# A change to a kernel

A Trainium2 kernel in raw Bass. Each change is traced through the code before it is run; then its result is given, and at the end why.

## The inputs

From the reference program:

~~~python
D_MODEL = 1024
BATCH = 1
SEQ = 1024
DEPTH = 1
DEC_BATCH = 1
DEC_SEQ = 1024
PAST_LEN = 128
N_HEADS_A = 8
HEAD_DIM_A = 64
DILATED_CONFIGS = ((128, 1), (512, 4), (2048, 16))
N_HEADS_B = 8
Q_LORA_RANK = 256
KV_LORA_RANK = 128
QK_NOPE_DIM = 64
QK_ROPE_DIM = 32
V_HEAD_DIM = 64
WIDTH_A = N_HEADS_A * HEAD_DIM_A
WIDTH_B = N_HEADS_B * V_HEAD_DIM
MIX_WIDTH = WIDTH_A + WIDTH_B
IN_PROJ_WIDTH = 3 * WIDTH_A + Q_LORA_RANK + KV_LORA_RANK + QK_ROPE_DIM
D_FF = 2816
CONV_WIDTH = 3
ROPE_THETA = 10000.0
EPS = 1e-6
Q_BLOCK = 128
NEG = -1e30
kernel_name = "hymba_dilated_mla_convffn_encoder"
_drawn_inputs = setup_inputs
def setup_inputs(seed: int = 0) -> dict:
    key = jax.random.key(seed)
    ks = jax.random.split(key, 20)
    f32 = jnp.float32
    def w(k, shape, fan_in):
        return jax.random.normal(k, shape, f32) * (fan_in ** -0.5)
    def gain(k, shape):
        return 1.0 + 0.1 * jax.random.normal(k, shape, f32)
    return {
        "x_prompt": jax.random.normal(ks[0], (BATCH, SEQ, D_MODEL), f32),
        "x_sample": jax.random.normal(ks[1], (DEC_BATCH, DEC_SEQ, D_MODEL), f32),
        "g_attn": gain(ks[2], (DEPTH, D_MODEL)),
        "w_in": w(ks[3], (DEPTH, D_MODEL, IN_PROJ_WIDTH), D_MODEL),
        "g_q_lora": gain(ks[4], (DEPTH, Q_LORA_RANK)),
        "w_uq": w(ks[5], (DEPTH, Q_LORA_RANK, N_HEADS_B * (QK_NOPE_DIM + QK_ROPE_DIM)), Q_LORA_RANK),
        "g_kv_lora": gain(ks[6], (DEPTH, KV_LORA_RANK)),
        "w_ukv": w(ks[7], (DEPTH, KV_LORA_RANK, N_HEADS_B * (QK_NOPE_DIM + V_HEAD_DIM)), KV_LORA_RANK),
        "g_out_a": gain(ks[8], (DEPTH, WIDTH_A)),
        "g_out_b": gain(ks[9], (DEPTH, WIDTH_B)),
        "w_o": w(ks[10], (DEPTH, MIX_WIDTH, D_MODEL), MIX_WIDTH),
        "g_ffn": gain(ks[11], (DEPTH, D_MODEL)),
        "w_up": w(ks[12], (DEPTH, D_MODEL, 2 * D_FF), D_MODEL),
        "w_conv": w(ks[13], (DEPTH, CONV_WIDTH, 2 * D_FF), CONV_WIDTH),
        "b_conv": 0.02 * jax.random.normal(ks[14], (DEPTH, 2 * D_FF), f32),
        "w_down": w(ks[15], (DEPTH, D_FF, D_MODEL), D_FF),
        "g_final": gain(ks[16], (D_MODEL,)),
    }
def setup_inputs(seed=0):
    import zlib
    import numpy as np
    out = dict(_drawn_inputs(seed))
    spreads = {}
    factors = {'b_conv': 5.052}
    for name, (base, spread) in spreads.items():
        noise = np.random.default_rng([zlib.crc32(name.encode()), seed]).standard_normal(out[name].shape)
        drawn = base * np.exp(spread * noise) if base else spread * noise
        out[name] = __import__('jax').numpy.asarray(drawn.astype(out[name].dtype))
    for name, factor in factors.items():
        out[name] = (out[name] * factor).astype(out[name].dtype)
    return out
~~~

## The kernel

This version passes the check below. Parts that the changes do not touch are left out, as marked.

~~~python
from contextlib import ExitStack
import concourse.bass as bass
from concourse import mybir
ALU = mybir.AluOpType
ACT = mybir.ActivationFunctionType
AXX = mybir.AxisListType.X
F32 = mybir.dt.float32
F32R = mybir.dt.float32r
BF16 = mybir.dt.bfloat16
P = 128
N_SEQ = 2
S = 1024
# ... lines 13 to 15 left out
HEADS = 8
HA = 64
ROT = 32
HB = HA + ROT
WA = HEADS * HA
RQ, RKV = 256, 128
RC = RQ + RKV
F = 2816
NCH = F // (2 * P)
COL = 256
# ... lines 26 to 28 left out
SCALE_A = float(HA) ** -0.5
# ... lines 30 to 39 left out
B_BLOCKS = 2 * B_HALF
QK_BLOCKS = 4 * U_QK
V0 = B_BLOCKS + QK_BLOCKS
BLOCKS = V0 + NT
SLOTS = 6
SLOT_SEQ = BLOCKS // SLOTS * 16
ROPES = 2 + 2 * U_QK
C_LAST = 5
OPS_A, OPS_B = 8, 4
# ... lines 49 to 59 stand in the diff
            return nc.alloc_sbuf_tensor_at(name, shape, dt, offset=BASE + int(offset_kb * 1024))
        def scratch(name, shape):
            return nc.dram_tensor(name, shape, F32, kind="Internal").ap()
        def sem(name):
            return ctx.enter_context(nc.semaphore(name))
# ... lines 65 to 71 stand in the diff
        sd = place("sd", [P, 32], F32, 2.875)
        rs = place("rs", [P, 32], F32, 3.0)
        mx = place("mx", [P, 4], F32, 3.125)
# ... lines 75 to 80 stand in the diff
        wc_lo = place("wc_lo", [P, NK, COL + KV_COLS], F32R, R_Q + 13)
        W_AT = (R_Q, R_Q + 16, R_O, R_Q)
        w_hi = [place(f"w_hi{u}", [P, NK, COL], F32R, W_AT[u]) for u in range(U_QK)]
        w_lo = [place(f"w_lo{u}", [P, NK, COL], F32R, W_AT[u] + 8) for u in range(U_QK)]
        wv_hi = place("wv_hi", [P, NK, WA], F32R, R_Q + 16)
        wv_lo = place("wv_lo", [P, NK, WA], F32R, R_O)
        wst = place("wst", [P, NK, COL], F32, R_Q + 48)
        ct_hi = place("ct_hi", [P, 3, S], F32R, R_C)
        ct_lo = place("ct_lo", [P, 3, S], F32R, R_C + 12)
# ... lines 90 to 97 left out
        at_hi = place("at_hi", [P, NK, S], F32R, R_X)
        at_lo = place("at_lo", [P, NK, S], F32R, R_X + 32)
# ... lines 100 to 104 left out
        NUQ, NUKV = HEADS * HB, HEADS * 2 * HA
# ... lines 106 to 116 left out
        d_qn = scratch("d_qn", (2, HEADS * HA, S))
        d_qr = scratch("d_qr", (2, 2, HEADS * 16, S))
        d_kn = scratch("d_kn", (2, HEADS * HA, S))
# ... lines 120 to 125 left out
        ot = place("ot", [P, 2 * P], F32, R_X + 30)
        prob = [place(f"prob{i}", [P, S], F32, R_X + 8 + 4 * i) for i in range(2)]
# ... lines 128 to 132 left out
        v2_b = [place(f"v2b{i}", [P, NT, P], F32R, R_X + 4 * i) for i in range(2)]
# ... lines 134 to 136 left out
        wo_hi = [place(f"wo_hi{i}", [P, NK, COL], F32R, R_X + 32 + 16 * i) for i in range(2)]
        wo_lo = [place(f"wo_lo{i}", [P, NK, COL], F32R, R_X + 40 + 16 * i) for i in range(2)]
        wost = place("wost", [P, NK, COL], F32, R_REST)
        gout = place("gout", [P, D], F32, R_REST + 8)
        xn = [place(f"xn{i}", [P, D], F32, R_X + 16 + 4 * i) for i in range(2)]
        gffn = place("gffn", [P, D], F32, R_X + 24)
        junk2 = place("junk2", [P, D], BF16, R_X + 28)
        wu_hi = [place(f"wu_hi{b}", [P, NK, P], F32R, R_X + 8 * b) for b in range(4)]
        wu_lo = [place(f"wu_lo{b}", [P, NK, P], F32R, R_X + 8 * b + 4) for b in range(4)]
        wd_hi = [place(f"wd_hi{f}", [P, D], F32R, R_X + 32 + 8 * f) for f in range(2)]
        wd_lo = [place(f"wd_lo{f}", [P, D], F32R, R_X + 36 + 8 * f) for f in range(2)]
        h_hi = [place(f"h_hi{f}", [P, S], F32R, R_X + 48 + 8 * f) for f in range(2)]
        h_lo = [place(f"h_lo{f}", [P, S], F32R, R_X + 52 + 8 * f) for f in range(2)]
# ... lines 150 to 154 left out
        pair = [ctx.enter_context(nc.psum_tensor(f"pair{i}", [P, 2 * 512], F32)) for i in range(4)]
        def bank(i):
            return pair[i // 2][:, 512 * (i % 2):512 * (i % 2) + 512]
        s_phase, s_passed = sem("phase_ended"), sem("wait_passed")
        s_idn, s_const, s_eps = sem("identity_landed"), sem("constants_landed"), sem("eps_set")
        s_x = [sem(f"x_tile_landed{i}") for i in range(2)]
        s_inw, s_gin, s_wst, s_whi, s_wlo = sem("input_tables_landed"), sem("input_gain_landed"), sem("w_unit_landed"), sem("w_hi_split"), sem("w_lo_split")
        s_ss, s_std, s_rs, s_xn = sem("squares_summed"), sem("rms_ready"), sem("rrms_ready"), sem("tile_normalised")
        s_tr, s_ahi, s_alo = sem("tile_transposed"), sem("act_hi_split"), sem("act_lo_split")
        s_mm, s_eva, s_evd = sem("unit_product_ready"), sem("unit_evicted_by_act"), sem("unit_evicted_by_dve")
        s_css, s_cstd, s_crs, s_cn = sem("c_squares"), sem("c_rms"), sem("c_rrms"), sem("c_normalised")
        s_ctr, s_chi, s_clo, s_rot = sem("c_transposed"), sem("c_hi_split"), sem("c_lo_split"), sem("rotary_products")
        s_tab = sem("rotary_tables_landed")
        s_bw, s_bwh, s_bwl = sem("b_weights_landed"), sem("b_weights_hi"), sem("b_weights_lo")
        s_blk, s_bhi, s_blo = sem("block_product_ready"), sem("block_hi_in_slot"), sem("block_lo_in_slot")
        s_rm, s_rr = sem("block_rotary_products"), sem("block_rotated")
        s_sl = [sem(f"slot_written_out{i}") for i in range(SLOTS)]
        s_logc = sem("log_count_landed")
        s_opa = [sem(f"a_operands_landed{i}") for i in range(2)]
        s_opb = [sem(f"b_operands_landed{i}") for i in range(2)]
        s_va = [sem(f"a_values_landed{i}") for i in range(2)]
        s_vb = [sem(f"b_values_landed{i}") for i in range(2)]
# ... lines 177 to 183 stand in the diff
        s_cw = [sem(f"conv_taps_landed{b}") for b in range(4)]
        s_uhi, s_ulo = sem("mlp_w_hi_split"), sem("mlp_w_lo_split")
        s_up, s_ci, s_c0, s_cv = sem("up_ready"), sem("conv_middle"), sem("conv_left"), sem("conv_done")
        s_sg, s_h, s_hhi, s_hlo = sem("gate_silu"), sem("hidden_ready"), sem("hidden_hi"), sem("hidden_lo")
        s_dn, s_ya = sem("down_ready"), sem("down_added")
        s_uph, s_cih, s_th = sem("last_up_half_ready"), sem("conv_half_middle"), sem("conv_half_step")
        s_hp, s_hhip, s_hlop = sem("hidden_part_ready"), sem("hidden_part_hi"), sem("hidden_part_lo")
        s_warm, s_whp = sem("table_loaded"), sem("w_hi_half_split")
        s_gf, s_out = sem("final_gain_landed"), sem("output_written")
        block = ctx.enter_context(nc.Block())
# ... lines 194 to 205 left out
        @block.sync
        def _(sp):
            def begin(s, ph):
                await_(sp, s_phase, s * (PHASES * ENGINES) + (ph * ENGINES + ONE))
            w_in_v = w_in.rearrange("(k p) n -> p k n", p=P)
            w_o_v = w_o.rearrange("(k p) n -> p k n", p=P)
            w_up_v = w_up.rearrange("(k p) n -> p k n", p=P)
            x_v = x_seqs.rearrange("(t p) n -> t p n", p=P)
            out_v = out.rearrange("(t p) n -> t p n", p=P)
            def load_first(row):
                sp.dma_start(xt[0][:], x_v[row]).then_inc(s_x[0], 16)
                sp.dma_start(gin[:], g_attn.partition_broadcast(P)).then_inc(s_gin, 16)
            def load_input_weights(row):
                sp.dma_start(wst[:], w_in_v[:, :, 3 * WA:3 * WA + RQ]).then_inc(s_wst, 16)
                sp.dma_start(xt[1][:], x_v[row + 1]).then_inc(s_x[1], 16)
# ... lines 221 to 227 stand in the diff
                await_(sp, s_out, s * (16 * NT) + ONE)
                sp.dma_start(glora[:, 0:RQ], g_q.partition_broadcast(P)).then_inc(s_inw, 16)
                sp.dma_start(glora[:, RQ:RC], g_kv.partition_broadcast(P)).then_inc(s_inw, 16)
                def load_unit(u):
                    await_(sp, s_wlo, s * U_ALL + u)
                    sp.dma_start(wst[:], w_in_v[:, :, (u - U_C) * COL:(u - U_C + 1) * COL]).then_inc(s_wst, 16)
                for t in range(2, NT):
                    await_(sp, s_tr, s * (3 * NT) + t - 1)
# ... lines 236 to 244 left out
                for table, values in ((cos_tb, cos_bt), (sin_tb, sin_bt), (cos_ta, cos_at), (sin_ta, sin_at)):
                    sp.dma_start(table[:], values).then_inc(s_tab, 16)
                def blocks_written(n):
                    for i in range(n - SLOTS, n):
                        await_(sp, s_sl[i % SLOTS], s * SLOT_SEQ + 16 * (i // SLOTS + 1) + ONE)
                def load_a(h):
                    e, rows = h % 2, slice(h * 32, (h + 1) * 32)
                    for a in range(2):
                        for r in range(2):
                            to = slice(a * HA + r * 32, a * HA + (r + 1) * 32)
# ... lines 255 to 257 left out
                def load_b(h):
                    e, nope = h % 2, slice(h * HA, (h + 1) * HA)
                    sp.dma_start(qb[e][0:HA].bitcast(F32), d_qn[:, nope, :].rearrange("a p n -> p a n")).then_inc(s_opb[e], 16)
                    sp.dma_start(kb[e][0:HA].bitcast(F32), d_kn[:, nope, :].rearrange("a p n -> p a n")).then_inc(s_opb[e], 16)
                    for r in range(2):
                        to = slice(HA + r * 16, HA + (r + 1) * 16)
                        sp.dma_start(qb[e][to].bitcast(F32),
                                     d_qr[:, r, h * 16:(h + 1) * 16, :].rearrange("a p n -> p a n")).then_inc(s_opb[e], 16)
                def load_shared_keys(e):
                    sp.dma_start(kb[e][HA:HB].bitcast(F32), d_kr.rearrange("a p n -> p a n")).then_inc(s_opb[e], 16)
# ... lines 268 to 311 left out
                with sp.Fori(2, U_O) as j:
                    await_(sp, s_wlo, s * U_ALL + j + U_IN)
                    sp.dma_start(wost[:], w_o_v[:, :, bass.ds(j * COL, COL)]).then_inc(s_wst, 16)
                def slot_free(u):
                    await_(sp, s_ulo, s * (6 * NCH) + u - 2)
                def load_up(b, c, slot):
                    col = (b % 2) * F + (b // 2) * P
                    sp.dma_start(ust[slot][:].rearrange("p (k n) -> p k n", k=NK),
                                 w_up_v[:, :, bass.ds(c * (2 * P) + col, P)]).then_inc(s_ust[slot], 16)
                def load_taps(b, c):
                    sp.dma_start(cw[b][:], conv_wb[:, bass.ds(c * 16 + 4 * b, 4)]).then_inc(s_cw[b], 16)
                def load_down(f, c, slot):
                    sp.dma_start(ust[slot][:], w_down[bass.ds(c * (2 * P) + f * P, P), :]).then_inc(s_ust[slot], 16)
# ... lines 325 to 333 left out
                sp.dma_start(gfin[:], g_final.partition_broadcast(P)).then_inc(s_gf, 16)
                with sp.Fori(0, NCH - 1) as c:
# ... lines 336 to 347 left out
                    load_down(f, NCH - 1, (6 * NCH - 2 + f) % 3)
                await_(sp, s_up, (s * NCH + NCH) * 4)
                load_input_weights(s * (-NT) + NT)
                for t in range(NT):
                    await_(sp, s_xn, s * (4 * NT) + 3 * NT + t + 1)
                    sp.dma_start(out_v[s * NT + t], x1[:, t, :]).then_inc(s_out, 16)
                end(sp)
            sp.wait_ge(s_out, N_SEQ * 16 * NT + ONE)
            for t in range(2):
# ... lines 357 to 362 stand in the diff
                n = len(passes)
                for i, (lhs, rhs) in enumerate(passes):
                    mm = pe.matmul(dst, lhs, rhs, start=(i == 0), stop=(i == n - 1))
                return mm
            def transpose_tile(src, dst):
                for k in range(NK):
                    tr = pe.transpose(dst[:, k * P:(k + 1) * P], src[:, k * P:(k + 1) * P], idn[:])
                tr.then_inc(s_tr, 1)
            def unit(t, whi, wlo, n, dst, at_hi, at_lo):
# ... lines 372 to 378 left out
            with pe.Fori(0, N_SEQ) as s:
                def c_transposed(tc):
# ... lines 381 to 383 left out
                    for k in range(3):
                        tr = pe.transpose(bank(6)[:, k * P:(k + 1) * P], cr[tc % 2][:, k * P:(k + 1) * P], idn[:])
                    tr.then_inc(s_ctr, 1)
                pe.wait_ge(s_ya, s * (NCH * NT) + YA_CREDIT)
# ... lines 388 to 392 left out
                for t in range(NT):
# ... lines 394 to 398 left out
                    if t == 0:
                        for u, c in enumerate((slice(0, COL), slice(COL, COL + KV_COLS))):
# ... lines 401 to 406 left out
                            mm = product(bank(0)[:, c], passes)
                            if u == 0:
                                next_x(1)
                        mm.then_inc(s_mm, 1)
                    else:
                        unit(t, wc_hi, wc_lo, COL + KV_COLS, bank(t % 4), at_hi, at_lo)
# ... lines 413 to 416 left out
                def lora_block(i, hi, lo, chunks, ch, tok, stationary_weights=True):
# ... lines 418 to 424 left out
                    product(bank((i + 4) % SLOTS), passes).then_inc(s_blk, 1)
# ... lines 426 to 428 left out
                for hf in range(2):
# ... lines 430 to 442 left out
                    for t in range(4):
                        tr = pe.transpose(bank((i + 10 + 4) % SLOTS)[0:ROT, t * P:(t + 1) * P], krot[:, 4 * hf + t, :], idn[:])
                    tr.then_inc(s_blk, 1)
                    for t in range(4):
                        at = (4 * hf + t) * P
                        lora_block(i + 11 + t, *ukv, slice(WA, 2 * WA), slice(at, at + P), False)
# ... lines 449 to 458 left out
                                           (w_lo[u][:, k, ch], at_hi[:, k, tok])]
                            product(pair[2 + (g + 1) % 2][:, r * HALF:(r + 1) * HALF], passes).then_inc(s_blk, 1)
                pe.wait_ge(s_wlo, s * U_ALL + U_IN)
                for t in range(NT):
                    tok = slice(t * P, (t + 1) * P)
                    in_slot(V0 + t - 3 if t >= 4 else B_BLOCKS)
                    passes = []
                    for k in range(NK):
# ... lines 467 to 473 stand in the diff
                def passes_b(e, q, k):
                    return [(qb[e][0:HB, 0, q], kb[e][0:HB, 0, k]), (qb[e][0:HB, 0, q], kb[e][0:HB, 1, k]),
                            (qb[e][0:HB, 1, q], kb[e][0:HB, 0, k])]
                def operands_a(e, h):
                    pe.wait_ge(s_opa[e], (s * (HEADS // 2) + h + 1) * (16 * OPS_A))
                def operands_b(e, h):
                    pe.wait_ge(s_opb[e], s * (16 * (HEADS // 2 * OPS_B + 1)) + (h + 1) * (16 * OPS_B) + 16)
                mixer_a = (passes_a, v2_a, operands_a, s_va)
                mixer_b = (passes_b, v2_b, operands_b, s_vb)
                def scores(mixer, e, t):
                    q = slice(t * P, (t + 1) * P)
                    for half in range(2):
                        k = slice(half * 512, half * 512 + 512)
                        mm = product(pair[t % 2][:, k], mixer[0](e, q, k))
                    mm.then_inc(s_sc, 1)
                def pv(mixer, e, n, h, g, half):
                    if half != 1:
                        pe.wait_ge(s_ptlo, n * 16 + 4 * g + 4 + LO_CREDIT)
                        if g == 0:
                            pe.wait_ge(mixer[3][e], (s * (HEADS // 2) + h + 1) * 16)
                        pe.wait_ge(s_ot, n * 4 + (g + ONE))
                    keys = range(NT) if half is None else range(half * NT // 2, (half + 1) * NT // 2)
                    v2 = mixer[1]
                    for k in keys:
                        pe.matmul(bank(6)[:, 0:2 * P], v2[e][:, k, :], pt_hi[g % 2][:, k, :],
                                  start=(k == 0), stop=False)
                        mm = pe.matmul(bank(6)[:, 0:2 * P], v2[e][:, k, :], pt_lo[g % 2][:, k, :],
                                       start=False, stop=(k == NT - 1))
                    if half != 0:
                        mm.then_inc(s_pv, 1)
                def osum(n, g):
# ... lines 505 to 513 stand in the diff
                        pe.wait_ge(s_ptlo, n * 16 + 2 * t + hb - 1 + LO_CREDIT)
                        for k in range(4):
                            c = (4 * hb + k) * P
                            tr = pe.transpose(bank(4 + hb)[:, k * P:(k + 1) * P], prob[t % 2][:, c:c + P], idn[:])
                        tr.then_inc(s_pt, 1)
                    if t + 3 < NT or nxt:
                        pe.wait_ge(s_pr, n * 8 + t + 2)
                    if t + 3 < NT:
                        scores(mixer, e, t + 3)
# ... lines 523 to 526 left out
                def body(mixer, nxt, e, n, h, h_next):
                    for off, t, a in BODY:
# ... lines 529 to 532 left out
                        if a is not None and (a < 3 or nxt):
                            osum(n, a)
# ... lines 535 to 552 left out
                with pe.Fori(0, HEADS // 2 - 1) as j:
# ... lines 554 to 557 left out
                with pe.Fori(0, HEADS // 2 - 1) as j:
# ... lines 559 to 562 left out
                osum(b0 + (HEADS - 1), 3)
# ... lines 564 to 571 left out
                def up(b, c, first, last=False):
# ... lines 573 to 580 left out
                    mm = up_half(b, 0)
                    if b == 3 and last:
                        mm.then_inc(s_uph, 1)
# ... lines 584 to 589 left out
                def wo_input(t):
                    pe.wait_ge(s_xn, s * (4 * NT) + NT + t + 1)
                    if t == 1:
                        pe.wait_ge(s_mid, s * (8 * HEADS) + (8 * HEADS + ONE))
# ... lines 594 to 597 left out
                for u in range(U_O):
                    pe.wait_ge(s_wlo, s * U_ALL + U_IN + u + 1)
                    for t in range(NT):
# ... lines 601 to 604 left out
                        pe.wait_ge(s_evd, s * EV_SEQ + u * NT + t - 3 + EV_CREDIT)
                        unit(t, wo_hi[u % 2], wo_lo[u % 2], COL, bank(t % 4), at2_hi, at2_lo)
# ... lines 607 to 611 left out
                pe.wait_ge(s_evd, s * EV_SEQ + U_O * NT - 2 + EV_CREDIT)
# ... lines 613 to 618 left out
                def down(c, tail):
# ... lines 620 to 623 left out
                    for t in range(NT):
                        if t == (PART // P if tail else 0):
                            pe.wait_ge(s_hlo, (s * NCH + c) * 2 + (2 + ONE))
                        tok = slice(t * P, (t + 1) * P)
                        pe.wait_ge(s_ya, (s * NCH + c) * NT + t - 1 + YA_CREDIT)
                        for half in range(2):
                            col = slice(half * 512, half * 512 + 512)
                            passes = []
                            for f in range(2):
                                passes += [(h_hi[f][:, tok], wd_hi[f][:, col]), (h_hi[f][:, tok], wd_lo[f][:, col]),
                                           (h_lo[f][:, tok], wd_hi[f][:, col])]
                            mm = product(pair[2 + t % 2][:, col], passes)
                        mm.then_inc(s_dn, 1)
# ... lines 637 to 643 left out
                with pe.Fori(1, NCH - 1) as c:
# ... lines 645 to 648 left out
        @block.scalar
        def _(act):
            def squares(src, n_cols, junk_buf, col, done, j0=0):
                act.activation(junk_buf[:, j0:j0 + n_cols], src, ACT.Square, accum_out=ss[:, col:col + 1]).then_inc(done, 1)
            def rms(col, n, n_cols, done, inc=True):
                op = act.activation(sd[:, col:col + n], ss[:, col:col + n], ACT.Sqrt, bias=eps[:, 0:1], scale=1.0 / n_cols)
# ... lines 655 to 674 left out
            with act.Fori(0, N_SEQ) as s:
# ... lines 676 to 681 left out
                def c_hi(tc):
                    act.wait_ge(s_ctr, s * NT + tc + 1)
                    act.copy(ct_hi[:, :, tc * P:(tc + 1) * P],
                             bank(6)[:, 0:3 * P].rearrange("p (k n) -> p k n", k=3)).then_inc(s_chi, 1)
                act_hi(0, pair[2], tb, at_hi)
                w_split(1, wst[:, :, 0:KV_COLS], wc_hi[:, :, COL:COL + KV_COLS])
                act.wait_ge(s_out, s * (16 * NT) + ONE)
                for t in range(NT):
# ... lines 690 to 697 left out
                    act.copy(c[:], bank(t % 4)[:, 0:RC + ROT]).then_inc(s_eva, 1)
# ... lines 699 to 736 left out
                def slot_free(i):
                    if i > 1:
                        write_out(i - 2)
                    act.wait_ge(s_sl[i % SLOTS], s * SLOT_SEQ + (16 * (i // SLOTS) + ONE))
# ... lines 741 to 744 left out
                def values_hi(i, src):
                    slot_free(i)
                    act.wait_ge(s_blk, s * BLOCKS + i + 1)
                    act.copy(v_parts(i)[:, :, 0:HA], src.rearrange("p (h x) -> p h x", x=HA)).then_inc(s_bhi, 1)
# ... lines 749 to 753 left out
                for hf in range(2):
                    i = hf * B_HALF
                    rotary_hi(i, hf, -SCALE_B)
                    for j in range(8):
                        block_hi(i + 2 + j, bank((i + 2 + j + 4) % SLOTS), -SCALE_B if j < 4 else 1.0)
                        if hf == 0 and 2 + j == C_LAST - 1:
                            c_hi(NT - 1)
                    block_hi(i + 10, bank((i + 10 + 4) % SLOTS), 1.0, ROT)
                    for t in range(4):
                        values_hi(i + 11 + t, bank((i + 11 + t + 4) % SLOTS))
# ... lines 764 to 774 left out
                for t in range(NT):
                    values_hi(V0 + t, bank(t % 4))
# ... lines 777 to 784 left out
                def evict(n, g):
                    act.wait_ge(s_pv, n * 4 + g + 1)
                    act.copy(ot[:], bank(6)[:, 0:2 * P]).then_inc(s_ot, 1)
                def step(n, t):
                    for hb in range(2):
                        act.wait_ge(s_pt, n * 16 + 2 * t + hb + 1)
                        act.copy(pt_hi[t // 2 % 2][:, 4 * hb:4 * hb + 4, t % 2 * P:(t % 2 + 1) * P],
                                 bank(4 + hb).rearrange("p (k n) -> p k n", k=4)).then_inc(s_pthi, 1)
                def body(e, n, more, unit_o=None, near_end=None):
                    for off, t, a in BODY:
# ... lines 795 to 799 left out
                            prob_tile(1 - e, n + 1, t + 1)
                        if a is not None:
                            evict(n, a)
                        if not off:
                            step(n, t)
                        elif more:
                            step(n + 1, t)
                        if t == 5 and unit_o is not None:
                            w_split(U_IN + unit_o, wost[:], wo_hi[unit_o][:])
# ... lines 809 to 820 stand in the diff
                for t in range(3):
                    prob_tile(0, a0, t + 1)
                    step(a0, t)
                with act.Fori(0, HEADS - 1) as j:
                    for e in range(2):
                        body(e, j * 2 + (a0 + e), True)
                body(0, a0 + (2 * HEADS - 2), True, 0)
                body(1, a0 + (2 * HEADS - 1), False, 1, first_o_stats)
                o_stats(1)
# ... lines 830 to 848 left out
                for t in range(NT):
                    act.wait_ge(s_evd, s * EV_SEQ + (U_O - 1) * NT + t + 1 + EV_CREDIT)
# ... lines 851 to 856 left out
                def conv(b, c):
# ... lines 858 to 861 left out
                    if b == 3:
                        act.wait_ge(s_hlo, (s * NCH + c) * 2 + (1 + ONE))
                    if b == 1:
                        act.wait_ge(s_hlo, (s * NCH + c) * 2 + ONE)
                    act.activation(dst[:], pair[b % 2][:], ACT.Identity, bias=cw[b][:, 3:4], scale=cw[b][:, 1:2]).then_inc(s_ci, 1)
                def conv_half(c, half):
                    K = (s * NCH + c) * 4 + 3
                    tok = slice(half * H, half * H + H)
                    if half == 0:
                        act.wait_ge(s_uph, s + 1)
                        act.wait_ge(s_cw[3], (s * NCH + c + 1) * 16)
                        act.wait_ge(s_hlo, (s * NCH + c) * 2 + (1 + ONE))
# ... lines 874 to 915 left out
                with act.Fori(1, NCH - 1) as c:
# ... lines 917 to 920 left out
                for t in range(NT):
                    act.wait_ge(s_ya, (s * NCH + NCH - 1) * NT + t + 1 + YA_CREDIT)
# ... lines 923 to 926 left out
        @block.vector
        def _(dve):
            def normalise(dst, src, gain, col, idx, halves=1):
                dve.wait_ge(s_std, idx + 1)
                dve.reciprocal(rs[:, col:col + halves], sd[:, col:col + halves]).then_inc(s_rs, 1)
                dve.wait_ge(s_rs, idx + 1)
                w = D // halves
                for i in range(halves):
                    c = slice(i * w, (i + 1) * w)
                    op = dve.scalar_tensor_tensor(dst[:, c], src[:, c], rs[:, col + i:col + i + 1], gain[:, c], ALU.mult, ALU.mult)
# ... lines 937 to 939 left out
                tok = slice(t * P, (t + 1) * P)
                dve.tensor_tensor(at_lo[:, :, tok], src[:].rearrange("p (k n) -> p k n", k=NK),
                                  at_hi[:, :, tok].bitcast(F32), ALU.subtract).then_inc(s_alo, 1)
            def rotate(dst, src, cos, sin, heads, width, ta, tb_, idx, done):
                h = width // 2
                bc = lambda a, n: a.unsqueeze(1).to_broadcast([P, heads, n])
                dve.tensor_tensor(ta, src, bc(cos, width), ALU.mult)
                dve.tensor_tensor(tb_[:, :, 0:h], src[:, :, h:width], bc(sin[:, 0:h], h), ALU.mult)
                dve.tensor_tensor(tb_[:, :, h:width], src[:, :, 0:h], bc(sin[:, h:width], h), ALU.mult).then_inc(s_rot, 1)
# ... lines 949 to 955 stand in the diff
            def unit_lo(i, src, hi, lo):
                dve.wait_ge(s_whi, i + 1)
                dve.tensor_tensor(lo, src, hi.bitcast(F32), ALU.subtract).then_inc(s_wlo, 1)
            def first_tile(s):
                dve.wait_ge(s_gin, (s + 1) * 16)
# ... lines 961 to 967 stand in the diff
                def w_split(u, src, hi, lo):
                    unit_lo(s * U_ALL + u, src, hi, lo)
                def xnorm(t):
                    normalise(xt[t % 2][:], xt[t % 2][:], gin[:], 2 * t, xb + t)
                def c_lo(tc):
                    dve.wait_ge(s_chi, s * NT + tc + 1)
                    tok = slice(tc * P, (tc + 1) * P)
                    dve.tensor_tensor(ct_lo[:, :, tok], bank(6)[:, 0:3 * P].rearrange("p (k n) -> p k n", k=3),
# ... lines 976 to 980 left out
                for t in range(NT):
# ... lines 982 to 990 left out
                    dve.scalar_tensor_tensor(c[:, 0:RQ], c[:, 0:RQ], rs[:, q0:q0 + 1], glora[:, 0:RQ], ALU.mult, ALU.mult)
                    dve.scalar_tensor_tensor(c[:, RQ:RC], c[:, RQ:RC], rs[:, q0 + 1:q0 + 2], glora[:, RQ:RC], ALU.mult, ALU.mult)
                    rotate(krot[:, t, :].unsqueeze(1), c[:, RC:RC + ROT].unsqueeze(1), cosb[:, t, :], sinb[:, t, :], 1, ROT,
                           pra[:].unsqueeze(1), prb[:].unsqueeze(1), s * NT + t, s_cn)
# ... lines 995 to 1002 left out
                def block_lo(i, src, scale, rows=P):
# ... lines 1004 to 1007 left out
                    else:
                        op = dve.scalar_tensor_tensor(lo, src[0:rows, :], scale, hi, ALU.mult, ALU.subtract)
                    op.then_inc(s_blo, 1)
                def values_lo(i, src):
                    dve.wait_ge(s_bhi, s * BLOCKS + i + 1)
                    dve.tensor_tensor(v_parts(i)[:, :, HA:P], src.rearrange("p (h x) -> p h x", x=HA),
                                      v_parts(i)[:, :, 0:HA].bitcast(F32), ALU.subtract).then_inc(s_blo, 1)
                def rotary_lo(i, k, t1, t2, cos, sin, scale):
# ... lines 1016 to 1018 left out
                    dve.tensor_tensor(rp[0][:], t1, cos, ALU.mult)
                    dve.tensor_tensor(rp[1][:], t2, sin, ALU.mult)
                    dve.tensor_tensor(rp[2][:], t2, cos, ALU.mult)
                    dve.tensor_tensor(rp[3][:], t1, sin, ALU.mult).then_inc(s_rm, 1)
                    dve.wait_ge(s_rm, s * ROPES + k + 1)
                    dve.tensor_tensor(rp[0][:], rp[0][:], rp[1][:], ALU.subtract).then_inc(s_rr, 1)
                    dve.tensor_tensor(rp[2][:], rp[2][:], rp[3][:], ALU.add).then_inc(s_rr, 1)
# ... lines 1026 to 1028 left out
                for hf in range(2):
                    i, tok = hf * B_HALF, slice(hf * HALF, (hf + 1) * HALF)
                    rotary_lo(i, hf, bank((i + 4) % SLOTS), bank((i + 5) % SLOTS), cos_tb[:, tok], sin_tb[:, tok], -SCALE_B)
                    for j in range(8):
                        block_lo(i + 2 + j, bank((i + 2 + j + 4) % SLOTS), -SCALE_B if j < 4 else 1.0)
                        if hf == 0 and 2 + j == C_LAST - 1:
                            c_lo(NT - 1)
                    block_lo(i + 10, bank((i + 10 + 4) % SLOTS), 1.0, ROT)
                    for t in range(4):
                        values_lo(i + 11 + t, bank((i + 11 + t + 4) % SLOTS))
# ... lines 1039 to 1052 left out
                for t in range(NT):
                    values_lo(V0 + t, bank(t % 4))
                end(dve)
                def row_min(mixer, n, t):
                    m = mx[:, t % 4:t % 4 + 1]
                    sc = pair[t % 2][:]
                    if mixer == 0:
                        await_(dve, s_sc, n * 8 + t + 1)
                        u0 = (NT - 1 - t) * P
                        dve.tensor_tensor_reduce(sc, sc, logc[:, u0:u0 + S], 1.0, 3e38, ALU.add, ALU.min, m).then_inc(s_max, 1)
                    else:
                        dve.wait_ge(s_sc, n * 8 + t + 1)
# ... lines 1065 to 1077 stand in the diff
                        dst = (slice(None), slice(4 * hb, 4 * hb + 4), slice(t % 2 * P, (t % 2 + 1) * P))
                        dve.tensor_tensor(pt_lo[t // 2 % 2][dst], bank(4 + hb).rearrange("p (k n) -> p k n", k=4),
                                          pt_hi[t // 2 % 2][dst].bitcast(F32), ALU.subtract).then_inc(s_ptlo, 1)
                def body(mixer, nxt, e, n, col, unit_o=None, near_end=None):
                    for off, t, a in BODY:
                        if a is not None:
                            sums(e, a)
                        if not off:
                            step(n, t)
                        elif nxt is not None:
                            step(n + 1, t)
                        if not off and t + 3 < NT:
                            row_min(mixer, n, t + 3)
                        elif nxt is not None:
                            row_min(nxt, n + 1, (t + 3) % NT)
# ... lines 1093 to 1104 stand in the diff
                    onorm(0)
                a0, b0 = s * (2 * HEADS), s * (2 * HEADS) + HEADS
                dve.wait_ge(s_logc, (s + 1) * 16)
                for t in range(3):
                    row_min(0, a0, t)
                for t in range(3):
                    step(a0, t)
                    row_min(0, a0, t + 3)
                with dve.Fori(0, HEADS // 2 - 1) as j:
                    for e in range(2):
                        body(0, 0, e, j * 2 + (a0 + e), j * (2 * HA) + e * HA)
                body(0, 0, 0, a0 + (HEADS - 2), (HEADS - 2) * HA)
                body(0, 1, 1, a0 + (HEADS - 1), (HEADS - 1) * HA)
                with dve.Fori(0, HEADS // 2 - 1) as j:
                    for e in range(2):
                        body(1, 1, e, j * 2 + (b0 + e), j * (2 * HA) + (WA + e * HA))
                body(1, 1, 0, b0 + (HEADS - 2), WA + (HEADS - 2) * HA, 0)
                body(1, None, 1, b0 + (HEADS - 1), WA + (HEADS - 1) * HA, 1, first_onorm)
                onorm(1)
                end(dve)
                def add_unit(u, t):
                    if u == 0:
                        dve.wait_ge(s_x1[t], (s + 1) * 16)
                    dve.wait_ge(s_mm, s * (MM_SEQ) + (1 + u) * NT + t + 1)
                    col = slice(u * COL, (u + 1) * COL)
                    dve.tensor_tensor(x1[:, t, col], bank(t % 4)[:, 0:COL], x1[:, t, col], ALU.add).then_inc(s_evd, 1)
                def split(u, slot, hi, lo):
                    dve.wait_ge(s_uhi, s * (6 * NCH) + u + 1)
                    dve.tensor_tensor(lo, ust[slot][:], hi.bitcast(F32), ALU.subtract).then_inc(s_ulo, 1)
                def split_up(b, u, slot):
# ... lines 1135 to 1165 left out
                def conv(b, c):
# ... lines 1167 to 1169 left out
                    dve.scalar_tensor_tensor(buf[:, 1:S], u[:, 0:S - 1], cw[b][:, 0:1], buf[:, 1:S], ALU.mult, ALU.add).then_inc(s_c0, 1)
                    dve.wait_ge(s_c0, K + 1)
                    dve.scalar_tensor_tensor(buf[:, 0:S - 1], u[:, 1:S], cw[b][:, 2:3], buf[:, 0:S - 1], ALU.mult, ALU.add).then_inc(s_cv, 1)
                def hidden(f, c):
# ... lines 1174 to 1176 left out
                    dve.tensor_tensor(cv[:], cg[:], cv[:], ALU.mult).then_inc(s_h, 1)
                    dve.wait_ge(s_hhi, i + 1)
                    dve.tensor_tensor(h_lo[f][:], cv[:], h_hi[f][:].bitcast(F32), ALU.subtract).then_inc(s_hlo, 1)
                def hidden_halves(c):
# ... lines 1181 to 1184 left out
                    dve.scalar_tensor_tensor(cv[:, 1:H], u[:, 0:H - 1], left, cv[:, 1:H], ALU.mult, ALU.add).then_inc(s_th, 1)
                    dve.wait_ge(s_th, 2 * s + 1)
                    dve.scalar_tensor_tensor(cv[:, 0:H - 1], u[:, 1:H], right, cv[:, 0:H - 1], ALU.mult, ALU.add).then_inc(s_th, 1)
                    dve.wait_ge(s_sg, i + 1)
                    dve.wait_ge(s_th, 2 * s + 2)
                    dve.tensor_tensor(cv[:, 0:PART], cg[:, 0:PART], cv[:, 0:PART], ALU.mult).then_inc(s_hp, 1)
# ... lines 1191 to 1193 left out
                    dve.scalar_tensor_tensor(cv[:, H:S], u[:, H - 1:S - 1], left, cv[:, H:S], ALU.mult, ALU.add).then_inc(s_c0, 1)
                    dve.wait_ge(s_c0, K + 1)
                    dve.scalar_tensor_tensor(cv[:, H - 1:S - 1], u[:, H:S], right, cv[:, H - 1:S - 1], ALU.mult, ALU.add).then_inc(s_cv, 1)
                    dve.wait_ge(s_cv, K + 1)
                    dve.tensor_tensor(cv[:, PART:S], cg[:, PART:S], cv[:, PART:S], ALU.mult).then_inc(s_h, 1)
                    dve.wait_ge(s_hhi, i + 1)
                    dve.tensor_tensor(h_lo[1][:, PART:S], cv[:, PART:S], h_hi[1][:, PART:S].bitcast(F32), ALU.subtract).then_inc(s_hlo, 1)
                def add_down(t, c):
                    dve.wait_ge(s_dn, (s * NCH + c) * NT + t + 1)
                    dve.tensor_tensor(x1[:, t, :], pair[2 + t % 2][:], x1[:, t, :], ALU.add).then_inc(s_ya, 1)
# ... lines 1204 to 1230 left out
                with dve.Fori(1, NCH - 1) as c:
# ... lines 1232 to 1242 left out
def tables():
    import numpy as np
    def rotary(width):
        half = width // 2
        inv = (np.float32(10000.0) ** (-np.arange(half, dtype=np.float32) * np.float32(2.0 / width))).astype(np.float32)
        ang = np.arange(S, dtype=np.float32)[:, None] * inv[None, :]
        cos, sin = np.cos(ang).astype(np.float32), np.sin(ang).astype(np.float32)
        per_tile = lambda a: np.ascontiguousarray(a.reshape(NT, P, width).transpose(1, 0, 2))
        return per_tile(np.concatenate([cos, cos], 1)), per_tile(np.concatenate([-sin, sin], 1))
    def rotary_t(width, heads):
        half = width // 2
        inv = (np.float32(10000.0) ** (-np.arange(half, dtype=np.float32) * np.float32(2.0 / width))).astype(np.float32)
        ang = np.tile(np.arange(S, dtype=np.float32)[None, :] * inv[:, None], (heads, 1))
        return np.cos(ang).astype(np.float32), np.sin(ang).astype(np.float32)
    ca, sa = rotary_t(HA, 4)
    cbt, sbt = rotary_t(ROT, HEADS)
    cb, sb = rotary(ROT)
    d = np.arange(MASK_W)[None, :] - (S - P) - np.arange(P)[:, None]
    count = sum(((np.abs(d) <= window // 2) & (d % dil == 0)).astype(np.int64)
# ... lines 1262 to 1268 stand in the diff
    import numpy as np
    import concourse.bacc as bacc
    from concourse.bass_utils import run_bass_kernel_spmd
    a = lambda v: np.ascontiguousarray(v)
    conv = np.concatenate([np.asarray(w_conv)[0], np.asarray(b_conv)], 0).reshape(4, 2, NCH, 2, P)
    conv = conv.transpose(4, 2, 3, 1, 0).reshape(P, NCH * 16)
    w_in0, w_uq0, w_ukv0 = np.asarray(w_in)[0], np.asarray(w_uq)[0], np.asarray(w_ukv)[0]
    qk = w_in0[:, 0:2 * WA].reshape(D, 2, 2, 4, 2, HA // 2).transpose(0, 2, 1, 4, 3, 5).reshape(D, 2 * WA)
    w_in0 = np.concatenate([qk, w_in0[:, 2 * WA:]], 1)
    uq = w_uq0.reshape(RQ, HEADS, HB)
    uq_rot = uq[:, :, HA:].reshape(RQ, HEADS, 2, ROT // 2).transpose(0, 2, 1, 3)
    w_uq0 = np.concatenate([uq[:, :, 0:HA].reshape(RQ, WA), uq_rot.reshape(RQ, HEADS * ROT)], 1)
    w_ukv0 = w_ukv0.reshape(RKV, HEADS, 2, HA).transpose(0, 2, 1, 3).reshape(RKV, 2 * WA)
    arrays = dict(
        x_seqs=np.concatenate([np.asarray(x_prompt).reshape(S, D), np.asarray(x_sample).reshape(S, D)], 0),
        g_attn=np.asarray(g_attn)[0], w_in=w_in0, g_q=np.asarray(g_q_lora)[0],
        w_uq=w_uq0, g_kv=np.asarray(g_kv_lora)[0], w_ukv=w_ukv0,
        g_out=np.concatenate([np.asarray(g_out_a)[0], np.asarray(g_out_b)[0]], 0),
        w_o=np.asarray(w_o)[0], g_ffn=np.asarray(g_ffn)[0], w_up=np.asarray(w_up)[0], conv_wb=conv,
        w_down=np.asarray(w_down)[0], g_final=np.asarray(g_final), **tables())
    nc = bacc.Bacc("TRN2", target_bir_lowering=False, num_devices=1)
    args = {}
    for name, v in arrays.items():
        arrays[name] = v = a(v)
        args[name] = nc.dram_tensor(f"in_{name}", v.shape, mybir.dt.from_np(v.dtype), kind="ExternalInput").ap()
    args["out"] = nc.dram_tensor("out_y", (N_SEQ * S, D), F32, kind="ExternalOutput").ap()
# ... lines 1295 to 1297 left out
    return y[0:S].reshape(np.asarray(x_prompt).shape), y[S:].reshape(np.asarray(x_sample).shape)
~~~

## The check

Each version is built for the chip and then run in the instruction-level simulator with its race detector on. The run must end, and the outputs must be finite and agree with the reference within bounds. A version can fail by a data race, a semaphore race, a deadlock, NaN or inf, wrong values, a read of memory that it has not written, or a refusal by the build. The simulator fills memory that was never written with NaN and refuses most reads of bytes that still belong to an earlier tile.

## Change 1, to the kernel above

~~~diff
--- before.py
+++ after.py
@@ -49,11 +49,12 @@
 PHASES = 4
 ENGINES = 4
 LO_CREDIT = 2
+OF_CREDIT = 2
 EV_CREDIT = 4
 YA_CREDIT = 2
 ONE = 1
 def encoder_kernel(nc: bass.Bass, x_seqs, g_attn, w_in, g_q, w_uq, g_kv, w_ukv, g_out, w_o, g_ffn,
-                   w_up, conv_wb, w_down, g_final, ident, stack_ident, cos_at, sin_at, cos_bt, sin_bt,
+                   w_up, conv_wb, w_down, g_final, ident, cos_at, sin_at, cos_bt, sin_bt,
                    cos_b, sin_b, minus_log_count, out):
     with ExitStack() as ctx:
         def place(name, shape, dt, offset_kb):
@@ -65,7 +66,6 @@
         BASE = 16512
         R_O, R_C, R_Q, R_X, R_REST = 3.5, 35.5, 67.5, 131.5, 195.5
         idn = place("idn", [P, P], F32, 0)
-        stk = place("stk", [P, HA], F32, 0.5)
         cosb = place("cosb", [P, NT, ROT], F32, 0.75)
         sinb = place("sinb", [P, NT, ROT], F32, 1.75)
         ss = place("ss", [P, 32], F32, 2.75)
@@ -75,6 +75,7 @@
         den = place("den", [P, 2, NT], F32, 3.1875)
         rden = place("rden", [P, 4], F32, 3.25)
         eps = place("eps", [P, 1], F32, 3.28125)
+        of = [place(f"of{i}", [P, 2, P], F32, R_X + 29 + 2 * i) for i in range(2)]
         warm = place("warm", [P, 1], F32, 3.4375)
         cw = [place(f"cw{b}", [P, 4], F32, 3.3125 + b / 32) for b in range(4)]
         wc_hi = place("wc_hi", [P, NK, COL + KV_COLS], F32R, R_Q)
@@ -177,7 +178,8 @@
         s_sc, s_max, s_pr = sem("scores_ready"), sem("row_min"), sem("probs_ready")
         s_pt, s_pthi, s_ptlo = sem("probs_transposed"), sem("pt_hi_split"), sem("pt_lo_split")
         s_pv, s_ot, s_rden = sem("pv_ready"), sem("ot_evicted"), sem("rden_ready")
-        s_mi, s_mid = sem("osum_ready"), sem("osum_bank_free")
+        s_mi, s_mid = sem("o_transposed"), sem("o_parts_scaled")
+        s_on = sem("o_parts_added")
         s_x1 = [sem(f"residual_landed{i}") for i in range(NT)]
         s_og, s_gf2 = sem("output_gain_landed"), sem("mlp_gain_landed")
         s_ust = [sem(f"mlp_slot_landed{i}") for i in range(3)]
@@ -221,7 +223,6 @@
             load_first(0)
             sp.dma_start(idn[:], ident).then_inc(s_idn, 16)
             load_input_weights(0)
-            sp.dma_start(stk[:], stack_ident).then_inc(s_const, 16)
             sp.dma_start(cosb[:], cos_b).then_inc(s_const, 16)
             sp.dma_start(sinb[:], sin_b).then_inc(s_const, 16)
             with sp.Fori(0, N_SEQ) as s:
@@ -357,6 +358,15 @@
                 sp.wait_ge(s_x[t], 16 * (N_SEQ * NT // 2 + 1))
             sp.wait_ge(s_gin, 16 * (N_SEQ + 1))
             sp.wait_ge(s_inw, 16 * (N_SEQ * 2))
+        @block.gpsimd
+        def _(pool):
+            with pool.Fori(0, N_SEQ) as s:
+                with pool.Fori(0, 2 * HEADS) as h:
+                    for g in range(4):
+                        at = s * (8 * HEADS) + (h * 4 + g + 1)
+                        pool.wait_ge(s_mid, at + ONE)
+                        pool.tensor_tensor(o[:, 2 * g:2 * g + 2, bass.ds(h * HA, HA)], of[g % 2][:, :, 0:HA],
+                                           of[g % 2][:, :, HA:P], ALU.add).then_inc(s_on, 1)
         @block.tensor
         def _(pe):
             def product(dst, passes):
@@ -467,7 +477,7 @@
                         passes += [(at_hi[:, k, tok], wv_hi[:, k, :]), (at_hi[:, k, tok], wv_lo[:, k, :]),
                                    (at_lo[:, k, tok], wv_hi[:, k, :])]
                     product(bank(t % 4), passes).then_inc(s_blk, 1)
-                pe.wait_ge(s_const, 16 * 3)
+                pe.wait_ge(s_const, 16 * 2)
                 end(pe)
                 def passes_a(e, q, k):
                     return [(q2[e][:, q], k2[e][:, 0, k]), (q2[e][:, q], k2[e][:, 1, k])]
@@ -505,9 +515,8 @@
                     pe.wait_ge(s_ot, n * 4 + (g + 1 + ONE))
                     pe.wait_ge(s_mid, n * 4 + (g + ONE))
                     for i in range(2):
-                        mm = pe.matmul(bank(7)[:, i * HA:(i + 1) * HA], ot[:, i * P:(i + 1) * P], stk[:],
-                                       start=True, stop=True)
-                    mm.then_inc(s_mi, 1)
+                        tr = pe.transpose(bank(7)[:, i * P:(i + 1) * P], ot[:, i * P:(i + 1) * P], idn[:])
+                    tr.then_inc(s_mi, 1)
                 def step(mixer, nxt, e, n, h_next, t):
                     pe.wait_ge(s_pr, n * 8 + t + 1)
                     for hb in range(2):
@@ -809,12 +818,12 @@
                         if off and t == 0 and near_end:
                             near_end()
                 def o_stats(t):
+                    act.wait_ge(s_on, (s * (2 * HEADS) + (2 * HEADS - 1)) * 4 + (t // 2 + 1 + OF_CREDIT))
                     act.activation(junk2[:, 0:WA], o[:, t, 0:WA], ACT.Square, accum_out=ss[:, 2 * t:2 * t + 1])
                     act.activation(junk2[:, WA:D], o[:, t, WA:D], ACT.Square, accum_out=ss[:, 2 * t + 1:2 * t + 2]).then_inc(s_ss, 1)
                     act.wait_ge(s_ss, xb + NT + t + 1)
                     rms(2 * t, 2, WA, s_std)
                 def first_o_stats():
-                    act.wait_ge(s_mid, (s * (2 * HEADS) + (2 * HEADS - 1)) * 4 + (1 + ONE))
                     o_stats(0)
                 a0 = s * (2 * HEADS)
                 prob_tile(0, a0, 0)
@@ -949,7 +958,7 @@
                 dve.wait_ge(s_rot, idx + 1)
                 dve.tensor_tensor(dst, ta, tb_, ALU.add).then_inc(done, 1)
             dve.memset(eps[:], EPS).then_inc(s_eps, 1)
-            for s_free, n in ((s_ptlo, LO_CREDIT), (s_evd, EV_CREDIT), (s_ya, YA_CREDIT), (s_mid, ONE), (s_ot, ONE),
+            for s_free, n in ((s_ptlo, LO_CREDIT), (s_evd, EV_CREDIT), (s_ya, YA_CREDIT), (s_mid, ONE), (s_ot, ONE), (s_on, OF_CREDIT),
                               (s_hlo, ONE), (s_phase, ONE), (s_out, ONE), *((s_sl[i], ONE) for i in range(SLOTS))):
                 for _ in range(n):
                     dve.sem_inc(s_free, 1)
@@ -961,7 +970,7 @@
                 normalise(xt[0][:], xt[0][:], gin[:], 0, s * (4 * NT))
             first_tile(0)
             unit_lo(0, wst[:], wc_hi[:, :, 0:COL], wc_lo[:, :, 0:COL])
-            dve.wait_ge(s_const, 16 * 3)
+            dve.wait_ge(s_const, 16 * 2)
             with dve.Fori(0, N_SEQ) as s:
                 xb = s * (4 * NT)
                 tb = s * (3 * NT)
@@ -1065,13 +1074,13 @@
                         dve.tensor_reduce(m, sc, AXX, ALU.min).then_inc(s_max, 1)
                 def sums(e, g):
                     dve.reciprocal(rden[:, g % 2 * 2:g % 2 * 2 + 2], den[:, e, 2 * g:2 * g + 2]).then_inc(s_rden, 1)
-                def osum(n, g, col):
+                def osum(n, g):
                     r2 = slice(g % 2 * 2, g % 2 * 2 + 2)
                     dve.wait_ge(s_mi, n * 4 + g + 1)
                     dve.wait_ge(s_rden, n * 4 + g + 1)
-                    dve.tensor_tensor(o[:, 2 * g:2 * g + 2, bass.ds(col, HA)],
-                                      bank(7)[:, 0:2 * HA].rearrange("p (i x) -> p i x", i=2),
-                                      rden[:, r2].unsqueeze(2).to_broadcast([P, 2, HA]), ALU.mult).then_inc(s_mid, 1)
+                    dve.wait_ge(s_on, n * 4 + (g - 2 + OF_CREDIT))
+                    dve.tensor_tensor(of[g % 2][:], bank(7)[:, 0:2 * P].rearrange("p (i x) -> p i x", i=2),
+                                      rden[:, r2].unsqueeze(2).to_broadcast([P, 2, P]), ALU.mult).then_inc(s_mid, 1)
                 def step(n, t):
                     for hb in range(2):
                         dve.wait_ge(s_pthi, n * 16 + 2 * t + hb + 1)
@@ -1093,12 +1102,13 @@
                         if t == 5 and unit_o is not None:
                             w_split(U_IN + unit_o, wost[:], wo_hi[unit_o][:], wo_lo[unit_o][:])
                         if a is not None:
-                            osum(n, a, col)
+                            osum(n, a)
                         if off and t == 0 and near_end:
                             near_end()
                 def onorm(t):
                     if t >= 2:
                         dve.wait_ge(s_tr, tb + NT + t - 1)
+                    dve.wait_ge(s_on, (s * (2 * HEADS) + (2 * HEADS - 1)) * 4 + (t // 2 + 1 + OF_CREDIT))
                     normalise(xn[t % 2], o[:, t, :], gout, 2 * t, xb + NT + t, halves=2)
                 def first_onorm():
                     dve.wait_ge(s_og, (s + 1) * 16)
@@ -1262,7 +1272,7 @@
                 for window, dil in ((128, 1), (512, 4), (2048, 16)))
     logc = np.where(count > 0, -np.log(np.maximum(count, 1)), -NEG_HUGE).astype(np.float32)
     eye = np.eye(P, dtype=np.float32)
-    return dict(ident=eye, stack_ident=np.concatenate([np.eye(HA, dtype=np.float32)] * 2, 0),
+    return dict(ident=eye,
                 cos_at=ca, sin_at=sa, cos_bt=cbt, sin_bt=sbt, cos_b=cb, sin_b=sb, minus_log_count=logc)
 def kernel(x_prompt, x_sample, g_attn, w_in, g_q_lora, w_uq, g_kv_lora, w_ukv, g_out_a, g_out_b, w_o,
            g_ffn, w_up, w_conv, b_conv, w_down, g_final):
~~~

### Trace

1. The diff in order.
- Constants: `OF_CREDIT = 2` is new, and the argument `stack_ident` goes.
- Buffers: `stk` goes. `of[0]` and `of[1]` are new, [P,2,P] F32, at R_X+29 and R_X+31.
- Semaphores: `s_mi` and `s_mid` get new labels, and `s_on` is new.
- sync: the `stk` load, one increment of 16 on `s_const`, goes.
- gpsimd: a new stream waits on `s_mid`, reads `of[g % 2]`, writes `o` and increments `s_on`.
- tensor: the `s_const` wait becomes 32. Two matmuls on `stk` become two transposes of `ot` into bank 7, columns 0:256.
- scalar: `o_stats` waits on `s_on`, and the `s_mid` wait in `first_o_stats` goes.
- vector: `s_on` gets 2 credits and the `s_const` wait becomes 32. `osum` writes `of[g % 2]` after an `s_on` wait, and `onorm` waits on `s_on`.
- host: `tables()` loses the stacked identity.

2. `s_const`. The remaining increments are those of `cosb` and `sinb`, 16 each, 32 in all. Both waits ask for `16 * 2`. Nothing printed in the changed kernel still names `stk`. This closes.

3. Is the new arithmetic right? `ot` holds 128 rows (64 from the high half of the values, 64 from the low half) by 256 queries. Transposing each 128-column block gives queries on partitions and 128 columns. `rden` scales each query, and the pool adds columns 0:HA to HA:P. The old product with two stacked identities added the same two halves. Scaling before the add gives the same value up to rounding. The values close.

4. Are the operands legal? The pool reads SBUF `of` and writes SBUF `o`, with no PSUM operand, so the rule in the Trainium skill's "PSUM — Partial Sum Buffer" that GpSimd cannot touch PSUM is kept. The vector instruction has one PSUM tensor and one SBUF tensor. The transposes are F32 and fill 256 x 4 = 1024 bytes of a 2048-byte bank. Each transpose writes its own columns and neither accumulates. Legality closes.

5. Bank 7 between groups. PE `osum(n, g)` waits for `s_mid >= n*4 + g + ONE`. Let G = n*4+g. After the vector multiply of group G-1, `s_mid` is G+ONE. The vector read of bank 7 for G-1 is therefore complete before the transposes of G. This closes.

6. Pool wait on `s_mid`. `at = s*64 + h*4 + g + 1`, and the wait is for at+1. Vector group G leaves `s_mid` at G+1+1. For s=0, h=0, g=0 the wait is 2 and group 0 raises 1 to 2. For s=0, h=15, g=3 it is 65, which is group 63. For s=1, h=0, g=0 it is 66, group 64. The pool reads each `of` only after its own write. This closes.

7. Reuse of `of`. There are four groups per head, so the slot parity is G % 2 across heads. Group G overwrites the slot that the pool reads for group G-2. Does the wait cover that read? The vector line is
`dve.wait_ge(s_on, n * 4 + (g - 2 + OF_CREDIT))`, that is `s_on >= G`.
The semaphore starts at 2, and each pool add raises it by 1, so after pool group K it stands at K+3.
- G=0 and G=1: waits 0 and 1, with nothing to protect.
- G=2: wait 2, met by the credits alone. Pool group 0, which reads `of[0]`, leaves 3.
- G=3: wait 3, met by pool group 0. The overwritten slot is group 1's, which leaves 4.
- Middle, n=5, g=1, G=21: wait 21, met by pool group 18. Slot `of[1]` was last read by group 19, which leaves 22.
- Last of the first sequence, G=63: wait 63, met by group 60. The slot belongs to group 61, which leaves 64.
The wait is one short every time. `o_stats` shows the other convention: group 0 finished is `0 // 2 + 1 + OF_CREDIT` = 3. Likewise the passing wait on `s_ya`, `t - 1 + YA_CREDIT`, protects a pair slot last used by t-2.

8. Does another chain order pool group G-2 before vector group G? The vector engine also waits for `s_mi` and `s_rden`. `s_mi` comes from PE, whose `osum` waits on `s_ot` and `s_mid`. `s_ot` comes from the scalar eviction, which waits on `s_pv`. `s_rden` is the vector engine's own. None of these adds a pool completion to what the vector engine's own waits on `s_on` show. Only the pool's increments of `s_on` carry one, and the printed readers of `s_on` are this wait, `o_stats` and `onorm`, the latter two only at the end of a sequence. The pool has its own instruction stream, so nothing holds it abreast of the vector engine. At G=2, the vector write of `of[0]` and the pool read for group 0 are unordered. In practice the pool add would usually finish first, which leaves the values right, but no semaphore establishes it.

9. Space around `of`. Each is 2*128*4 = 1024 bytes: `of[0]` covers R_X+29..30 and `of[1]` R_X+31..32. `ot` is 30..31, `prob` 8..16, `v2_b` 0..8, `xn` 16..24 and `gffn` 24..28. These are disjoint. `wo_hi[0]` starts at 32. `junk2` is [P, 1024] BF16, 2 KiB, at 28..30, so `junk2[:, WA:D]` is exactly 29..30, the bytes of `of[0]`.

10. Is that overlap ordered? In the last head `near_end` calls `o_stats(0)`, which waits `s_on >= 63 - 3 + 3`, that is 15*4 + 1 + 2 = 63 for s=0. Pool group 60 (g=0) satisfies it. Group 62 (g=2) uses `of[0]` again, written by the vector engine and read by the pool. The scalar wait says nothing about either. The scalar engine evicts group 2 at some earlier entry of `BODY`, but the vector multiply follows that eviction through PE, and no printed scalar wait covers the multiply. `o_stats(1)` has the same threshold. `BODY` itself is left out, yet no place of `near_end` in it changes what 63 proves. If the accesses did meet, squares in bf16 would corrupt part of head 15's output. This is a second race of the same kind.

11. The reads of `o`. For tile t, `o_stats` and `onorm` wait for group t//2 of the last head: t=7 asks for 60+4+2 = 66, which is pool group 63. Earlier heads' adds precede it in the pool's count. The reads of `o` close, and so does later reuse of `of` by `wu_lo[3]` (28..32), since t=7's waits cover the last pool read.

12. Deadlock? The vector wait asks for no more than earlier pool groups deliver, and the pool waits only for the vector engine. No cycle forms. `s_on` receives its credits from the vector engine before the first `s_mid` from `osum`, so pool increments come later, and thresholds are met in one order.

13. Weighing. The first fault met is the short wait in `osum`: from group 2 of the first head, the vector write of `of[g % 2]` is unordered with the pool's read two groups back, on every schedule as far as semaphores go. The `junk2` overlap with `of[0]` follows at the end of the first sequence. Neither makes a deadlock or breaks the build. The forecast is a data race in SBUF.

Verdict before the run: it fails with a data race (chance of passing: 4 in 100).

### Result

The version failed with a data race.

~~~text
RaceCondition: Single-core race (core 0)
WRITE(of0_59) without proper synchronization with prior op READ(of0_59) which is Pool instruction #6, but this WRITE is only synchronized with Pool instructions through #4.
Prior Instruction I-897 :  PL TensorTensor out=[dt.float32@o_113_set:R[Pool_tmp_902][[8192, 128], [1024, 2], [1, 64]]] in=[dt.float32@of0_59_set:[[256, 128], [128, 2], [1, 64]], dt.float32@of0_59_set+64:[[256, 128], [128, 2], [1, 64]]] op=AluOpType.add  update:S[o_parts_added]++1
Current Instruction I-9513 : DVE TensorTensor wait:S[o_parts_added]>=R[DVE_tmp_9473] out=[dt.float32@of0_59_set:[[256, 128], [1, 256]]] in=[dt.float32@pair3_set+512:[[1024, 128], [1, 256]], dt.float32@rden_57_set:[[4, 128], [1, 2], [0, 128]]] op=AluOpType.mult  update:S[o_parts_scaled]++1
  F
~~~

## Trying a fix

Step 7 found this: I-9513 is the `osum` write of `of0`, synchronized through Pool #4 while Pool #6, I-897, reads it. The wait must count group G-2. Step 10's `junk2` overlap needs mending too: both squares can share `junk2[:, 0:WA]`, ordered by a semaphore.

~~~diff
--- before.py
+++ after.py
@@ -181,4 +181,5 @@
         s_mi, s_mid = sem("o_transposed"), sem("o_parts_scaled")
         s_on = sem("o_parts_added")
+        s_oj = sem("o_first_half_squared")
         s_x1 = [sem(f"residual_landed{i}") for i in range(NT)]
         s_og, s_gf2 = sem("output_gain_landed"), sem("mlp_gain_landed")
@@ -820,6 +821,7 @@
                 def o_stats(t):
                     act.wait_ge(s_on, (s * (2 * HEADS) + (2 * HEADS - 1)) * 4 + (t // 2 + 1 + OF_CREDIT))
-                    act.activation(junk2[:, 0:WA], o[:, t, 0:WA], ACT.Square, accum_out=ss[:, 2 * t:2 * t + 1])
-                    act.activation(junk2[:, WA:D], o[:, t, WA:D], ACT.Square, accum_out=ss[:, 2 * t + 1:2 * t + 2]).then_inc(s_ss, 1)
+                    act.activation(junk2[:, 0:WA], o[:, t, 0:WA], ACT.Square, accum_out=ss[:, 2 * t:2 * t + 1]).then_inc(s_oj, 1)
+                    act.wait_ge(s_oj, s * NT + t + 1)
+                    act.activation(junk2[:, 0:WA], o[:, t, WA:D], ACT.Square, accum_out=ss[:, 2 * t + 1:2 * t + 2]).then_inc(s_ss, 1)
                     act.wait_ge(s_ss, xb + NT + t + 1)
                     rms(2 * t, 2, WA, s_std)
@@ -1079,5 +1081,5 @@
                     dve.wait_ge(s_mi, n * 4 + g + 1)
                     dve.wait_ge(s_rden, n * 4 + g + 1)
-                    dve.wait_ge(s_on, n * 4 + (g - 2 + OF_CREDIT))
+                    dve.wait_ge(s_on, n * 4 + (g - 1 + OF_CREDIT))
                     dve.tensor_tensor(of[g % 2][:], bank(7)[:, 0:2 * P].rearrange("p (i x) -> p i x", i=2),
                                       rden[:, r2].unsqueeze(2).to_broadcast([P, 2, P]), ALU.mult).then_inc(s_mid, 1)
~~~

For group G the wait becomes G+1, which is what pool group G-2 leaves; groups 0 and 1 pass on the credits. The squares now stay in R_X+28..29, below `of[0]`. No wait asks for later work, so no cycle forms. The new count assumes one `o_stats` call per tile and sequence, likely from `s_ss`. What remains is a left-out buffer that overlaps `of`, or a use of bank 7 beyond column 128. Chance of passing: 83 in 100.

The patched version passed the check.

The run confirms that the patched version passes; it was not run on a chip. The wait cures the reported fault with exactly the order needed and keeps the whole change. The new `junk2` lines take the squares off the bytes of `of[0]`, and the `s_oj` wait orders the second square after the first. No run tested that hunk alone. One `o_stats` call per tile was guessed from left-out lines; the pass agrees with it.

## Why change 1 failed

A two-slot buffer may be refilled for group G once its reader has finished group G-2. The rule comes from the message and the code's counts. Before the change `osum` wrote `o` itself, so no second engine read a buffer between the multiply and `o`; `s_mid` freed bank 7 and, through the wait in `first_o_stats`, ordered the scalar reads of tiles 0 and 1 of `o`. The Trainium skill's "Trainium Architecture — The Big Picture" calls unsynchronised access by independent engines a real hazard. A chip could thus overwrite `of[0]` before Pool has read it.

The trace in hindsight. The forecast was right. Step 7 decided it by counting the wait one short, and the message bears out step 8: no other chain orders the write of `of0` after the read by Pool.

Step 8's "would usually finish first" is a guess. Step 10's "at some earlier entry of `BODY`" rests on left-out lines and is not shown for `o_stats(0)`. Its second race still stands through `o_stats(1)`: that call follows the whole body, and its threshold of 63 proves only add 60, not group 62. No run shows that race. The patched version lacks it, since both squares stay in `junk2[:, 0:WA]`, at R_X+28 to 29.

To carry over. When a change hands a two-slot buffer to another engine behind a credited semaphore, compute the value left by the reader two groups back and compare it with the writer's wait; a lower wait is safe only if another chain of waits orders the two. Also compare the buffer's bytes with every scratch buffer used while any of its groups is still in flight.
